# A change to a kernel

A Trainium2 kernel in raw Bass. Each change is traced through the code before it is run; then its result is given, and at the end why.

## The inputs

From the reference program:

~~~python
D_MODEL = 1024
BATCH = 1
SEQ = 256
DEPTH = 1
GRID_W = 64
CTX_LEN = 256
N_BRANCH = 3
BRANCH_WIDTH = D_MODEL // 2
POOL_WINDOWS = (2, 4, 8, 16)
POOL_GROUPS = len(POOL_WINDOWS)
POOL_GROUP_DIM = BRANCH_WIDTH // POOL_GROUPS
DIFF_HEAD_DIM = 64
DIFF_HEADS = BRANCH_WIDTH // (2 * DIFF_HEAD_DIM)
DIFF_V_DIM = 2 * DIFF_HEAD_DIM
DIFF_QK_WIDTH = DIFF_HEADS * 2 * DIFF_HEAD_DIM
DIFF_V_WIDTH = DIFF_HEADS * DIFF_V_DIM
ROPE_AXIS_FREQS = DIFF_HEAD_DIM // 4
ROPE_THETA = 10000.0
Q_BLOCK = 128
RWKV_HEAD = 64
RWKV_HEADS = BRANCH_WIDTH // RWKV_HEAD
RWKV_WIDTH = RWKV_HEADS * RWKV_HEAD
DECAY_LORA = 64
AAA_LORA = 64
GATE_LORA = 128
RWKV_SPLITS = (RWKV_WIDTH, RWKV_WIDTH, RWKV_WIDTH, 2 * DECAY_LORA, 2 * AAA_LORA, GATE_LORA)
RWKV_IN = 3 * RWKV_WIDTH + 2 * DECAY_LORA + 2 * AAA_LORA + GATE_LORA
IN_SPLITS = (BRANCH_WIDTH, DIFF_QK_WIDTH, DIFF_QK_WIDTH, DIFF_V_WIDTH, RWKV_IN, N_BRANCH * D_MODEL)
N_GROUPS = 4
EXPERTS_PER_GROUP = 8
TOP_K = 2
N_MOD = 6
def setup_inputs(seed=0):
    out = dict(first_inputs(seed))
    for name, value in second_inputs(seed + 1).items():
        if name != "x":
            out[name + "_2"] = value
    return out
def setup_inputs(seed=0):
    import zlib
    import numpy as np
    out = dict(_drawn_inputs(seed))
    spreads = {}
    factors = {'norm1_g': 2.801,
     'pool_scale': 2.903,
     'q_norm_g': 6.383,
     'k_norm_g': 5.819,
     'lambda_qk': 8.0,
     'subln_g': 4.424,
     'decay_w2': 4.473,
     'aaa_a2': 3.102,
     'k_k': 3.183,
     'gn_w': 6.814,
     'gn_b': 7.977,
     'mla_q_norm_2': 8.0,
     'mla_kv_norm_2': 8.0,
     'na_rel_bias_2': 28.394,
     'swa_sinks_2': 56.404}
    for name, (base, spread) in spreads.items():
        noise = np.random.default_rng([zlib.crc32(name.encode()), seed]).standard_normal(out[name].shape)
        drawn = base * np.exp(spread * noise) if base else spread * noise
        out[name] = jnp.asarray(drawn.astype(out[name].dtype))
    for name, factor in factors.items():
        out[name] = (out[name] * factor).astype(out[name].dtype)
    return out
~~~

## The kernel

This version passes the check below. Parts that the changes do not touch are left out, as marked.

~~~python
import math
from contextlib import ExitStack
import numpy as np
import concourse.bass as bass
from concourse import mybir
F32 = mybir.dt.float32
U32 = mybir.dt.uint32
I32 = mybir.dt.int32
ALU = mybir.AluOpType
ACT = mybir.ActivationFunctionType
AX = mybir.AxisListType.X
P = 128
# ... lines 13 to 23 left out
CH = 64
NCH = T // CH
NE, NG, EPG = 32, 4, 8
# ... lines 27 to 63 left out
def constants():
# ... lines 65 to 72 left out
    c["restart"] = np.tile((np.arange(T) % CH != 0).astype(np.float32), (P, 1))
# ... lines 74 to 76 left out
    for d in range(2):
        before = a < b if d == 0 else a > b
        upto = a <= b if d == 0 else a >= b
        after = a > b if d == 0 else a < b
        own = np.arange(P)[:, None] // 64 == d
        stack.append(np.concatenate([np.where(own, before & bd, before), upto], 1))
        diag.append(np.concatenate([after & bd, before & ~bd], 1))
# ... lines 84 to 94 left out
    for w in POOL_WINDOWS:
        lo = np.clip(np.arange(SEQ) - w // 2, 0, SEQ - 1)
        hi = np.clip(np.arange(SEQ) + w // 2 - 1, 0, SEQ - 1)
        cnt.append(1.0 / (hi - lo + 1))
# ... lines 99 to 151 left out
class Side:
    def __init__(self, nc, eng, name, full, back, chain, reads, named):
        self.nc, self.eng, self.name = nc, eng, name
        self.full, self.back, self.chain = full, back, chain
        self.reads, self.named = reads, named
# ... lines 157 to 160 left out
        if self.it is None or key not in self.step:
            return value
        return value + self.it * self.step[key]
    def take(self):
        bank, n = self.reads[self.n_read]
        self.n_read += 1
        self.eng.wait_ge(self.full, self.at("full", n))
        return bank
    def gives(self, ins):
        ins.then_inc(self.back, 1)
        self.n_back += 1
        self.eng.wait_ge(self.back, self.at("back_" + self.name, self.n_back))
    def given(self, ins):
        ins.then_inc(self.back, 1)
        self.n_back += 1
# ... lines 176 to 184 left out
def build(nc, dram, out):
    with ExitStack() as ctx:
# ... lines 187 to 217 left out
        banks = [ctx.enter_context(nc.psum_tensor(f"bank{i}", [P, 512], F32)) for i in range(8)]
# ... lines 219 to 235 left out
        full, chain = S("product_complete"), {n: S(f"{n}_step") for n in ("act", "dve")}
# ... lines 237 to 248 left out
        reads = {"act": [], "dve": []}
        tile_free = []
        act_s = Side(nc, nc.scalar, "act", full, back["act"], chain["act"], reads["act"], S)
        dve_s = Side(nc, nc.vector, "dve", full, back["dve"], chain["dve"], reads["dve"], S)
# ... lines 253 to 282 left out
        SC = {}
        for hh, (stack, power, seed) in enumerate(((15360, 20736, 23808), (16384, 21760, 24064))):
            SC[hh] = dict(
                SK=region(stack, 1024, "p (d j n) -> p d j n", d=2, j=4),
                MA=region(power, 512, "p (j n) -> p j n", j=4),
                Ad=region(power + 512, 256, "p (j n) -> p j n", j=4),
                Bo=region(power + 768, 256, "p (j n) -> p j n", j=4),
                Pt=region(seed, 256, "p (j n) -> p j n", j=4),
# ... lines 291 to 294 left out
        HALVES = (slice(0, 64), slice(64, 128))
# ... lines 296 to 298 left out
        def decay_of(step):
            c = chunks(step)
            at = small[:, c[0]:c[0] + 1]
            return bass.AP(at.tensor, at.offset, [at.ap[0], (4 * NCH + c[1] - c[0], 2), (NCH, 4), (0, 64)])
# ... lines 303 to 327 left out
        before, item_row = region(4936, NE), region(4968, SPARE + 1)
# ... lines 329 to 385 left out
        def keys_at(x):
            lo, hi = (512 * (x - 1), 4096 + 512 * (x - 1)) if x else (19456, 19968)
            at = region(lo, 1)
            return [bass.AP(at.tensor, at.offset + CH * z, [at.ap[0], (hi - lo, 2), (2 * CH, NCH // 2), (1, CH)]) for z in range(2)]
        def rate_and_key(x):
            return keys_at(x) if x < 4 else keys_at(x)[::-1]
        def key_pair(x, c):
            lo, hi = (512 * (x - 1), 4096 + 512 * (x - 1)) if x else (19456, 19968)
            return region((lo if c < NCH // 2 else hi) + 2 * CH * (c % (NCH // 2)), 2 * CH)
# ... lines 395 to 404 left out
        HALF = HALVES
        def diff_pairs():
            out = []
            for h in range(4):
                for qt in range(2):
                    qs = slice(qt * P, (qt + 1) * P)
                    out.append(pair(len(out), ATT, [(q_in[r, h, qs], k_in[r, h, :]) for r in HALF], T,
                                    [lambda x, h=h: v_in[:, x, h * P:(h + 1) * P]], w1a[:, h, qs], comb=True))
            return out
        def behind_zeros(part):
            return bass.AP(no_bias.tensor, no_bias.offset, [no_bias.ap[0], (part.offset - no_bias.offset, 2), (1, SEQ)])
        def even_pairs():
# ... lines 417 to 419 left out
            for hp in range(4):
                for i in range(4):
                    nk, qs = T if i >= 2 else CTX, slice(i * P, (i + 1) * P)
                    out.append(pair(len(out), base, [(qf[0:96, h, qs], kf[0:96, h, 0:nk]) for h in (2 * hp, 2 * hp + 1)],
                                    nk, heads(mv, hp), osb[:, hp, qs]))
            for hp in range(4):
                for i in range(4):
                    nk, qs = T if i >= 2 else CTX, slice(i * P, (i + 1) * P)
                    bias = [behind_zeros(nab[:, h, (i - 2) * SEQ:(i - 1) * SEQ]) for h in (2 * hp, 2 * hp + 1)] if i >= 2 else None
                    out.append(pair(len(out), base, [(naq[r, hp, qs], nak[r, hp, 0:nk]) for r in HALF],
# ... lines 430 to 432 left out
        def swa_pairs():
            out = []
            for j in range(8):
                for qt in range(2):
                    qs = slice(qt * P, (qt + 1) * P)
                    band = swa_c[:, qt * T:(qt + 1) * T].rearrange("p (s t) -> p s t", s=2)
                    out.append(pair(len(out), ATT2, [(oq[r, j, qs], okk[r, :]) for r in HALF], T,
# ... lines 440 to 457 left out
        def _(pe):
            st = {"n": 0, "rr": 0, "unit": 0, "loop": None, "banks": 8, "full": full, "back": back, "ring": ring_full, "free": tile_free}
            gave = {"act": 0, "dve": 0}
            last_user = [None] * 8
# ... lines 462 to 467 left out
            def job(reader, own=False):
                b = 7 if own else st["rr"] % st["banks"]
                st["rr"] += not own
                if last_user[b] is not None:
                    who, n = last_user[b]
                    pe.wait_ge(st["back"][who], at("back_" + who, n))
                return b, reader
            def done(j, last):
                b, reader = j
                last.then_inc(st["full"], 1)
                st["n"] += 1
                gave[reader] += 1
                last_user[b] = (reader, gave[reader])
                reads[reader].append((banks[b], st["n"]))
# ... lines 482 to 485 left out
            def unit(n=1):
# ... lines 487 to 492 left out
                if o + n == UPT:
                    st["free"].append(st["n"] + 1)
# ... lines 495 to 498 left out
            def mm(o, l, r, start, stop, **kw):
                return nc.tensor.matmul(o, l, r, start=start, stop=stop, **kw)
            def phase(k):
                if st["n"]:
                    pe.wait_ge(full, st["n"])
# ... lines 504 to 510 left out
            def modulation(g):
# ... lines 512 to 523 left out
                if k < KD - 1:
                    last.then_inc(full, 1)
# ... lines 526 to 538 left out
            def norm(name, sq, cols, halves=False, between=None, each=None):
# ... lines 540 to 548 left out
                if halves:
# ... lines 550 to 552 left out
                for k in range(KD):
                    pe.wait_ge(S("squared_" + name), k + 1)
                    last = sums(k, (2, 3) if halves else range(4))
# ... lines 556 to 578 left out
            def project(m_tiles, cols, reader, normed=None):
                n = cols.stop - cols.start
                for m in range(m_tiles):
                    j = job(reader)
# ... lines 583 to 621 left out
            def project_tok(reader, src=A, between=lambda i: None):
                w = [unit(4) for _ in range(KD)]
                st["free"][-2] = st["free"][-1] = st["n"] + 4
                for i in range(4):
                    j = job(reader)
# ... lines 627 to 630 left out
            def attention(name, pairs, between=lambda u: None):
# ... lines 632 to 634 left out
                for u in range(n + 3):
                    if u < n:
                        it = pairs[u]
                        js = [job("act"), job("act")]
                        last = [None, None]
                        for c in range(0, it["nk"], SEQ):
                            for x in range(2):
                                l, r = it["qk"][x]
                                last[x] = mm(banks[js[x][0]][:, c:c + SEQ], l, r[:, c:c + SEQ], True, True)
                        for x in range(2):
                            done(js[x], last[x])
                        scored[name].append(([reads["act"][-2], reads["act"][-1]], gave["act"]))
# ... lines 647 to 675 left out
            def turned_out(m):
# ... lines 677 to 684 left out
                marks.setdefault("turned_out", []).append((banks[j[0]], st["n"]))
            def ffn_down(n, name):
# ... lines 687 to 692 left out
                for m in range(KD // 2):
                    js = [None] * 7
                    for part, ks in enumerate(DOWN):
                        w = unit(UPT)
                        final = part == len(DOWN) - 1
# ... lines 698 to 701 left out
                        for x, (l, r, weights, tokens) in enumerate((
                                (lambda k: a(0, 0, k), x11, 0, 0), (lambda k: a(0, 1, k), x21, 0, 0), (s4, x22, 3, 0),
                                (s2, t2, 1, 2), (s3, t3, 2, 3), (s1, t1, 1, 1), (lambda k: a(1, 1, k), t4, 0, 4))):
                            if part == 0:
                                js[x] = job("dve")
                            if weights:
                                pe.wait_ge(S("weights_summed_" + name), 3 * tile + weights)
                            if tokens and m == 0:
                                pe.wait_ge(S("hidden_summed_" + name), 4 * part + tokens)
                            for k in ks:
                                last = mm(banks[js[x][0]][:, 0:q], l(k - ks[0]), r(k), k == 0, k == FH - 1)
                            if final:
                                done(js[x], last)
                        if not final:
                            last.then_inc(full, 1)
                            st["n"] += 1
                        marks["down_" + name].append(st["n"])
# ... lines 719 to 803 left out
            for x in range(8):
# ... lines 805 to 809 left out
                rooted.append(gave["act"])
# ... lines 811 to 818 left out
                if x >= 4:
# ... lines 820 to 824 left out
                    keys_rooted.append(gave["act"])
# ... lines 826 to 842 left out
            for part, (wname, src) in enumerate((("w2", u_w), ("a2", u_a))):
                for jt in range(4):
                    js = [job("act"), job("act")]
                    for d in range(2):
                        last = mm(banks[js[d][0]][:, :], sw1[wname][64 * d:64 * d + 64, jt * P:(jt + 1) * P],
                                  src[64 * d:64 * d + 64, :], True, True)
                        done(js[d], last)
                    marks["lora"][part, jt] = gave["act"]
                    second_slab(AT_LORA + 4 * part + jt)
            for jt in range(4):
                j = job("act")
                last = mm(banks[j[0]][:, 0:SEQ], sw1["g2"][:, jt * P:(jt + 1) * P], u_g, True, True)
                done(j, last)
            branch = [lambda k: pool_out[:, k, :], lambda k: att_out[:, k, :], lambda k: rwo[:, k, :]]
            marks["gated"] = {}
            def gated(m, n):
                j = job("act")
                for k in range(KD):
                    last = mm(banks[j[0]][:, 0:SEQ], unit(), A[:, k, LAT], k == 0, k == KD - 1)
                done(j, last)
                marks["gated"][m, n] = gave["act"]
                j = job("dve")
                for k in range(JT):
                    if n == 2 and m == 0:
                        pe.wait_ge(S("rwkv_out"), k + 1)
                    last = mm(banks[j[0]][:, 0:SEQ], unit(), branch[n](k), k == 0, k == JT - 1)
                done(j, last)
            pe.wait_ge(back["dve"], pooled)
            pe.wait_ge(S("heads_normed"), 4)
            for what, of in BEHIND:
                if what == "mods":
                    for g in of:
                        modulation(g)
                else:
                    for m in of:
                        gated(m, 0)
                        if m == EARLY - 2:
                            modulation_out()
                        gated(m, 1)
            phase(1)
            st["banks"] = 8
            def quad(o, l, r, start=True, stop=True):
                for hh in range(2):
                    h = slice(64 * hh, 64 * hh + 64)
                    last = mm(o[h], l[h], r[h], start, stop)
                return last
            def ar(d, jt, c):
                x = 4 * d + jt
                return ARL[:, x, c - 4, :] if c >= NCH // 2 else ARC[:, x, c, :]
            def stacks(step):
                two = 128 if step >= NCH // 2 else 64
                for d in range(2):
                    js = [job("dve"), job("dve")]
                    c = chunks(step)[d]
                    for jt in range(4):
                        both = key_pair(4 * d + jt, c)
                        for part in (d, 1 - d):
                            for hh, h in enumerate(HALVES):
                                b = banks[js[hh][0]][:, :].rearrange("p (j n) -> p j n", j=4)
                                ins = mm(b[HALVES[part], jt, 0:two], both[h, CH * part:CH * part + CH],
# ... lines 903 to 908 stand in the diff
                cs = chunks(step)
                tk = lambda c: slice(c * CH, (c + 1) * CH)
                ready = {}
                for d in range(2):
                    j = job("act")
                    for jt in range(4):
                        last = nc.tensor.transpose(banks[j[0]][:, jt * P:(jt + 1) * P], key_pair(4 * d + jt, cs[d]), ident)
                    done(j, last)
                for hh, h in enumerate(HALVES):
                    j = job("dve")
                    b = banks[j[0]][:, 0:256].rearrange("p (j n) -> p j n", j=4)
                    for jt in range(4):
                        for d in range(2):
                            last = mm(b[HALVES[d], jt, :], ar(d, jt, cs[d])[h, 0:64], key_pair(4 * d + jt, cs[d])[h, CH * d:CH * d + CH], True, True)
                    done(j, last)
                for first in ([cs[1]] if cs[0] == cs[1] + 1 else [cs[0] - 1, cs[1]]):
                    j = job("act")
                    for jt in range(4):
                        last = nc.tensor.transpose(banks[j[0]][:, jt * P:(jt + 1) * P],
                                                   region(17408 + 512 * jt + CH * first, 2 * CH), ident)
                    done(j, last)
                values = gave["act"]
                squared, seeded, keyed, mixed = {}, {}, {}, {}
                across = gave["dve"]
                if step not in AHEAD:
                    stacks(step)
                for level in range(5):
                    for hh in range(2):
                        w = SC[hh]
                        if level == 0:
                            pe.wait_ge(back["dve"], across - 1 + hh)
                            if step not in AHEAD:
                                pe.wait_ge(S("stack_in"), 2 * (step - AHEAD.stop) + hh + 1)
                        else:
                            pe.wait_ge(back["act"], squared[hh])
                        if level == 1:
# ... lines 945 to 950 stand in the diff
                            for jt in range(4):
                                last = quad(b[:, jt, :], w["MA"][:, jt, 64:128], w["Pt"][:, jt, :])
                            done(j, last)
                            seeded[hh] = gave["dve"]
                        if level < 4:
                            j = job("act")
                            b = banks[j[0]][:, :].rearrange("p (j n) -> p j n", j=4)
                            for jt in range(4):
                                for d, g in enumerate(HALVES):
                                    mk = w["SK"][g, d, jt, 0:64] if level == 0 else w["MA"][g, jt, 0:64]
                                    ak = w["Ad"][g, jt, :] if level == 0 else w["MA"][g, jt, 64:128]
                                    if level < 3:
                                        mm(b[g, jt, 0:64], ak, mk, True, True)
                                    last = mm(b[g, jt, 64:128], mk, ak, True, True)
                            done(j, last)
                            squared[hh] = gave["act"]
                    if level == 3 and step:
                        for hh, h in enumerate(HALVES):
                            pe.wait_ge(S("state_ready"), step)
                            pe.wait_ge(back["act"], keyed[hh])
                            j = job("dve")
                            b = banks[j[0]][:, 0:256].rearrange("p (j n) -> p j n", j=4)
                            for jt in range(4):
                                for d in range(2):
                                    last = mm(b[HALVES[d], jt, :], ar(d, jt, cs[d])[h, 0:64], wkv[h, d, jt, :], True, True)
                            done(j, last)
                    if level == 0:
                        pe.wait_ge(back["act"], values)
                        for hh in range(2):
                            j = job("act")
                            b = banks[j[0]][:, 0:256].rearrange("p (j n) -> p j n", j=4)
                            for jt in range(4):
                                for d in range(2):
                                    k = HALVES[1 - d]
                                    last = mm(b[HALVES[d], jt, :], SC[hh]["SK"][k, d, jt, 0:64], UV[d][k, jt, hh, :], True, True)
                            done(j, last)
                            keyed[hh] = gave["act"]
                by_unit = lambda j: banks[j[0]][:, :].rearrange("p (d j n) -> p d j n", d=2, j=4)
                by_tile = lambda j: banks[j[0]][:, 0:256].rearrange("p (j n) -> p j n", j=4)
                near, far, solved = {}, {}, {}
                for hh in range(2):
                    w = SC[hh]
                    pe.wait_ge(back["dve"], seeded[hh])
                    pe.wait_ge(back["act"], keyed[hh])
                    near[hh] = job("act")
                    for jt in range(4):
                        last = quad(by_tile(near[hh])[:, jt, :], w["Pt"][:, jt, :], w["X"][:, jt, :], jt == 0, jt == 3)
                    done(near[hh], last)
                    mixed[hh] = gave["act"]
                for hh in range(2):
                    w = SC[hh]
                    pe.wait_ge(back["act"], mixed[hh])
                    far[hh] = job("act")
                    for jt in range(4):
                        last = quad(by_tile(far[hh])[:, jt, :], w["Bo"][:, jt, :], w["MA"][:, jt, 0:64])
                    done(far[hh], last)
                    mixed[hh] = gave["act"]
                for hh in range(2):
                    w = SC[hh]
                    pe.wait_ge(back["act"], mixed[hh])
                    for jt in range(4):
                        for g in HALVES:
                            last = mm(by_tile(near[hh])[g, jt, :], w["Pt"][g, jt, :], w["MA"][g, jt, 64:128], False, True,
# ... lines 1014 to 1016 left out
                each = [(d, jt, hh, h) for d in range(2) for jt in range(4) for hh, h in enumerate(HALVES)]
# ... lines 1018 to 1031 left out
                if lat:
                    for d, jt, hh, h in each:
                        last = mm(y[h, d, jt, :], SC[hh]["SK"][:, d, jt, 64:128], UV[d][:, jt, hh, :], False, d + jt == 4)
# ... lines 1035 to 1068 left out
            js = [job("dve"), job("dve")]
            for k in range(KD):
                normed_in("n2", k, False, True)
                for i in range(2):
                    last = mm(banks[js[i][0]][:, 0:36], A[:, k, CTX + i * P:CTX + (i + 1) * P],
                              sw1["router"][:, k * 36:(k + 1) * 36], k == 0, k == KD - 1)
                    if k == KD - 1:
                        done(js[i], last)
# ... lines 1077 to 1107 left out
            def two_experts(reader, src, tiles):
                j = job(reader)
                for t in range(tiles):
# ... lines 1111 to 1116 left out
                    if t < tiles - 1:
                        last.then_inc(st["full"], 1)
# ... lines 1119 to 1188 left out
            st.update(n=PER["n"], unit=BODY * UPT, rr=0, full=full_x, back=back_x, ring=ring_x, free=free_x)
            gave.update(act=PER["act"], dve=PER["dve"])
            for x, who in enumerate(ORDER):
                last_user[x % 8] = (who, ORDER[:x + 1].count(who))
# ... lines 1193 to 1216 left out
            last_user[:] = [None] * 8
# ... lines 1218 to 1231 left out
            norm("n3", sq_b, slice(0, T), halves=True)
# ... lines 1233 to 1310 left out
            for x in range(9):
                project(1, slice(0, T) if x == 8 else LAT, "act", "n5" if x == 0 else None)
                copied.append(gave["act"])
# ... lines 1314 to 1336 left out
        def _(act):
# ... lines 1338 to 1344 left out
            def norm(name, sq, cols, after=None, halves=False, pairs=None):
                n = cols.stop - cols.start
                f(small[:, LM + 6:LM + 7], eps_c[:, 0:1], ACT.Sqrt)
                if halves:
                    a.signals(f(sq[:, :, 0:CTX], H[:, :, 0:CTX], ACT.Square), "context_squared")
                for k in range(KD):
                    if halves:
                        act.wait_ge(back["dve"], marks[after]["dve"] + k // 2 + 1)
                        a.signals(f(sq[:, k, LAT], H[:, k, LAT], ACT.Square), "squared_" + name)
                        continue
# ... lines 1355 to 1360 left out
                a.gives(f(rs_t[:, 0:n // 4], b[:, 0:n // 4], ACT.Sqrt, bias=eps_c[:, 0:1], scale=1.0 / D))
            def modulate(name, cols, shift):
                late = name == "n1"
                for k in range(KD):
                    if cols.start != 0 and k % 2:
                        continue
# ... lines 1367 to 1370 left out
                    if late and k % 2:
                        continue
# ... lines 1373 to 1379 left out
            def copies(n, dst, scale=1.0):
                for x in range(n):
                    b = a.take()
                    o = dst(x)
                    a.given(f(o, view(b, o), ACT.Copy, scale=scale))
# ... lines 1385 to 1390 left out
            def attention(name, pairs, between=lambda u: None):
                n = len(pairs)
                for u in range(n + 2):
# ... lines 1394 to 1403 left out
                    if 0 <= u - 2 < n:
                        it = pairs[u - 2]
                        for x in range(len(it["pv"])):
                            b = a.take()
                            a.given(f(it["t"][x][:, 0:it["nk"]], b[:, 0:it["nk"]], ACT.Copy))
# ... lines 1409 to 1413 left out
            def modulation(x):
                if x % KD == KD - 1:
                    b = a.take()
                    a.given(f(rs_t[:, :], b[:, :], ACT.Copy))
# ... lines 1418 to 1431 left out
            for x in range(8):
# ... lines 1433 to 1439 left out
                a.gives(f(rs2[:, x % 2, 0:n], b[:, 0:n], ACT.Sqrt, bias=eps_c[:, 2:3] if x < 4 else eps_c[:, 0:1],
# ... lines 1441 to 1457 left out
            act.wait_ge(S("lam_dots"), 1)
            f(small[:, LM + 2:LM + 4], small[:, LM:LM + 2], ACT.Exp).then_inc(S("lam_exp"), 1)
            attention("diff", diff_pairs(), second_slab)
            second_slab(AT_NORM - 1)
            act.wait_ge(S("diff_evac"), 1)
            for h in range(4):
                a.signals(f(w1b[:, h, :], w1a[:, h, :], ACT.Square), "diff_sq")
            for h in range(4):
                b = a.take()
                a.given(f(dstd[:, h, :], b[:, 0:SEQ], ACT.Sqrt, bias=eps_c[:, 0:1], scale=1.0 / P))
            act.wait_ge(S("shifted"), 1)
            a.signals(f(u_w, u_w, ACT.Tanh), "lora_in")
            a.signals(f(u_g, u_g, ACT.Sigmoid), "lora_in")
            for h in range(4):
                second_slab(AT_NORM + h)
            for part, (dst, bias) in enumerate(((LW, "w0"), (AG, "a0"))):
                for jt in range(4):
                    for x in (jt, 4 + jt):
                        if part == 1 and x in (4, 5):
                            act.wait_ge(S("heads_normed"), 2 * (x - 3))
                        b = a.take()
                        a.given(f(dst[:, x, :], b[:, :], ACT.Sigmoid, bias=Q(bias, x)))
                    second_slab(AT_LORA + 4 * part + jt)
            for jt in range(4):
                b = a.take()
                a.given(f(g_out[:, jt, :], b[:, 0:SEQ], ACT.Copy))
            def early(lo, hi):
                for i in range(lo, hi):
                    gated(i // 2, i % 2)
                    if i in (3, 7):
                        modulation(LEFT[-KD - 1] if i == 3 else LEFT[-1])
            early(0, TAKEN[0])
            for x in range(8):
                act.wait_ge(S("cumulated"), x + 1)
                f(dch[:, x, :], tots[:, x, :], ACT.Exp, scale=LOG_DECAY)
                f(e1, cumt, ACT.Exp, scale=LOG_DECAY)
                f(e2, e4, ACT.Exp, scale=LOG_DECAY)
                a.signals(f(e3, cumt, ACT.Exp, scale=-LOG_DECAY), "exps")
                early(TAKEN[x], TAKEN[x + 1])
            barrier(a, "", 1)
            for step in range(NCH):
                cs = chunks(step)
                for d in range(2):
                    b = a.take()
                    a.given(f(BK[d], b[:, :].rearrange("p (j n) -> p j n", j=4), ACT.Copy))
                turned_values = lambda: a.take()[:, :].rearrange("p (j h n) -> p j h n", j=4, h=2)
                b = turned_values()
                ins = f(UV[0][HALVES[1]], b[HALVES[1]], ACT.Copy)
                if cs[0] != cs[1] + 1:
                    a.given(ins)
                    b = turned_values()
# ... lines 1509 to 1514 stand in the diff
                    if level == 0:
                        for hh in range(2):
                            b = a.take()[:, 0:256].rearrange("p (j n) -> p j n", j=4)
                            a.given(f(SC[hh]["X"], b, ACT.Copy))
                for part in range(2):
                    for hh in range(2):
                        b = a.take()[:, 0:256].rearrange("p (j n) -> p j n", j=4)
                        a.given(f(SC[hh]["MA"][:, :, 64 * part:64 * part + 64], b, ACT.Copy))
                for hh in range(2):
                    b = a.take()[:, 0:256].rearrange("p (j n) -> p j n", j=4)
                    f(UV[0][HALVES[0], :, hh, :], b[HALVES[0]], ACT.Copy)
                    a.given(f(UV[1][HALVES[1], :, hh, :], b[HALVES[1]], ACT.Copy))
                if step in (4, 5):
                    b = a.take()[:, :].rearrange("p (d j n) -> p d j n", d=2, j=4)
                    f(ysum[:, cs[0] - 4, :, :], b[:, 0, :, :], ACT.Copy)
                    a.given(f(ysum[:, cs[1] - 4, :, :], b[:, 1, :, :], ACT.Copy))
            gated(EARLY, 0)
            act.dma_start(xtok2, dram["xin2"]).then_inc(S("x2_in"), 16)
            act.wait_ge(S("y_var"), 1)
            a.signals(f(small[:, GNC:GNC + 16], small[:, GNC:GNC + 16], ACT.Sqrt, bias=eps_c[:, 1:2], scale=1.0 / 64),
                      "y_std")
            gated(EARLY, 1)
            for n in range(2):
                gated(EARLY + 1, n)
            for m in range(KD):
                gated(m, 2)
            norm("n2", sq_m, LAT, after="res_n2")
            modulate("n2", LAT, mod1[:, 48:64])
            for k2 in range(4):
                b = a.take()
                a.given(f(H[:, 2 * k2:2 * k2 + 2, 0:CTX], b[:, :].rearrange("p (k t) -> p k t", k=2), ACT.Copy))
            f(small[:, LM + 6:LM + 7], eps_c[:, 0:1], ACT.Exp)
            for half in range(2):
                for i in range(2):
                    b = a.take()
                    a.given(f(tok2[:, i, half * 512:(half + 1) * 512], b[:, :], ACT.Copy))
                if half == 0:
                    act.wait_ge(S("group_max"), 1)
                    for i in range(2):
                        ins = f(r8[:, 180 + 4 * i:184 + 4 * i], logit[:, i, 0:4], ACT.Exp, bias=r8[:, 168 + i:169 + i],
                                accum_out=r8[:, 170 + i:171 + i])
                    ins.then_inc(S("group_exp"), 1)
            act.wait_ge(S("top_two"), 1)
            f(r8[:, 174:176], r8[:, 172:174], ACT.Exp).then_inc(S("top_exp"), 1)
            act.dma_start(sw[:, 0:SW2_W], dram["sw2"]).then_inc(S("small_in"), 16)
            for half in range(2):
                b = a.take()
                a.given(f(hte[:, half * 512:(half + 1) * 512], b[:, :], ACT.Copy))
            b = a.take()
            a.given(f(sgl, b[:, :], ACT.Silu))
            for k in range(0, DENSE, 2):
                b = a.take()
                a.given(f(A[:, k, :], b[:, :], ACT.Copy))
            b = a.take()
            a.given(f(actT, b[:, :], ACT.Copy))
            b = a.take()
            a.given(f(yex[:, 0:512], b[:, :], ACT.Copy))
            b = a.take()
            a.given(f(hte[:, 512:1024], b[:, :], ACT.Copy))
            n_rounds = rounds(act)
            outer = a.n_back
            a.full, a.back, a.n_back = full_x, back_x["act"], PER["act"]
            with nc.scalar.Fori(0, n_rounds) as it:
                a.it, a.step = it, {"full": PER["n"], "back_act": PER["act"], "back_dve": PER["dve"]}
# ... lines 1579 to 1581 left out
                a.given(f(actT, b[:, :], ACT.Copy))
                b = a.take()
                a.given(f(hte[:, 512:1024], b[:, :], ACT.Copy))
                b = a.take()
                a.given(f(yex[:, 0:512], b[:, :], ACT.Copy))
            a.it = None
            a.full, a.back, a.n_back = full, back["act"], outer
            act.wait_ge(back_x["act"], n_rounds * PER["act"] + PER["act"])
            act.wait_ge(back["act"], a.n_back)
            norm("n3", sq_b, slice(0, T), after="experts_out", halves=True)
# ... lines 1592 to 1597 left out
            for x in range(2):
                b = a.take()
                a.gives(f(mla_rk if x else rs_t[:, :], b[:, :], ACT.Sqrt, bias=eps_c[:, 0:1],
                          scale=1.0 / (256 if x == 0 else 128)))
            copies(3, lambda i: nav[:, 1 + i, :])
            for h in range(0, 8, 2):
                b = a.take()
                a.given(f(qf[0:96, h, :], b[0:96, :], ACT.Copy, scale=96 ** -0.5))
            copies(1, lambda j: pair_first[0], 64 ** -0.5)
            for h in range(8):
                b = a.take()
                a.given(f(kf[0:64, h, :], b[0:64, :], ACT.Copy))
            copies(1, lambda j: pair_first[1], 64 ** -0.5)
            copies(1, lambda j: pair_first[0])
            for i in range(4):
                b = a.take()
                a.given(f(mv[:, i, :], b[:, :], ACT.Copy))
# ... lines 1615 to 1621 left out
            def ffn(n, name):
                q = n // 2
                for m in range(FT):
                    z = fbufs[n][m % 2]
                    b = a.take()
                    a.given(f(z[:, 7, :], b[:, 0:q], ACT.Copy))
# ... lines 1628 to 1643 left out
            for m in range(KD // 2):
                b, n = marks["turned_out"][m]
                act.wait_ge(full, n)
# ... lines 1647 to 1653 left out
            for i in range(2):
                f(res[:, i, 0:512].rearrange("p (m c) -> p m c", m=2), A[:, 4 * i:4 * i + 2, 0:CTX], ACT.Copy,
# ... lines 1656 to 1661 left out
        def _(dve):
# ... lines 1663 to 1681 left out
            def norm(name, cols, m, part, g=None):
                n = cols.stop - cols.start
                late = name == "n1"
                def coefficients():
                    sc = m[:, 16 * part:16 * part + 16]
# ... lines 1687 to 1696 left out
                if late:
                    for k in range(KD):
                        ins = tt(A[:, k, cols], H[:, k, cols], spread[:, 0:n], MUL)
                    v.gives(ins)
# ... lines 1701 to 1708 left out
                for k in range(KD + 1):
# ... lines 1710 to 1717 left out
                    if y < 0 or not both and y % 2 == 0:
                        continue
# ... lines 1720 to 1727 left out
                    else:
                        at = 16 * (part - 1) + c
                        ins = ts(z, z, coef[:, c:c + 1], m[:, at:at + 1], MUL, ADD)
                    ins.then_inc(S(("normed_ctx_" if both else "normed_odd_") + name), 1)
            def attention(name, pairs, between=lambda u: None):
                n = len(pairs)
                for u in range(n + 4):
# ... lines 1735 to 1739 left out
                    if u < n:
# ... lines 1741 to 1745 left out
                        for x, (b, count) in enumerate(scored[name][u][0]):
                            dve.wait_ge(full, count)
# ... lines 1748 to 1776 left out
            def rotate(dst, cos, sin, tmp, name=None, rows=slice(0, P)):
# ... lines 1778 to 1780 left out
                v.gives(tt(tmp, b, sin, MUL))
# ... lines 1782 to 1793 left out
            for g, w in enumerate(POOL_WINDOWS):
# ... lines 1795 to 1830 left out
            def shift(m):
# ... lines 1832 to 1844 left out
                v.gives(stt(out=ds[:, :, 0:SEQ - 1], in0=ss[:, :, 1:SEQ], scalar=Q("mu1", m),
# ... lines 1846 to 1878 left out
            def gated(m, n):
# ... lines 1880 to 1883 left out
                if n == 0:
                    v.gives(ins)
                else:
                    v.gives(ins)
# ... lines 1888 to 1913 left out
            for x in range(8):
# ... lines 1915 to 1918 left out
                v.does(V.tensor_copy(tots[:, x, :], c3[:, :, CH - 1]))
                if d == 0:
                    ins = tt(e4, cumt, lw, SUB)
                else:
                    v.does(tt(l3, tots[:, x, :].unsqueeze(2).broadcast_to((P, NCH, CH)), c3, SUB))
# ... lines 1924 to 1940 left out
            for jt in range(4):
                v.does(V.tensor_copy(rk_t[:, jt, :], RKs[:, jt, :]))
            barrier(v, "", 1)
            bc = lambda mk: mk.unsqueeze(1).broadcast_to((mk.shape[0], 4, mk.shape[1]))
            j4 = lambda b, n=512: b[:, 0:n].rearrange("p (j n) -> p j n", j=4)
            def masked(d, hh, b, lo, hi):
                return tt(SC[hh]["SK"][:, d, :, lo:hi], j4(b)[:, :, lo:hi], bc(C("stack")[:, d * P + lo:d * P + hi]), MUL)
            def crossing(d, hh, b):
                g = HALVES[d]
                return tt(SC[hh]["Bo"][g], j4(b)[g, :, 0:64], bc(C("diag")[g, 64:128]), MUL)
            def stacks(step):
                held = []
                for d in range(2):
                    for hh in range(2):
                        b = v.take()
                        if step in AHEAD:
                            masked(d, hh, b, 0, 64 if step < NCH // 2 else 128)
                            v.given(crossing(d, hh, b))
                        else:
                            ins = masked(d, hh, b, 0, 64)
                            if d == 1:
                                ins.then_inc(S("stack_in"), 1)
                            held.append((d, hh, b))
                return held
            held = stacks(0)
            for step in range(NCH):
                cs = chunks(step)
                for hh in range(2):
                    b = v.take()
                    v.given(tt(SC[hh]["Ad"], j4(b, 256), bc(C("diag")[:, 0:64]), MUL))
                masks = v.n_back
                if step not in AHEAD:
                    held = stacks(step)
                for d, hh, b in held[0:2]:
                    masked(d, hh, b, 64, 128)
                    v.given(crossing(d, hh, b))
                if step in AHEAD:
                    dve.wait_ge(back["dve"], masks)
                else:
                    dve.wait_ge(S("stack_in"), 2 * (step - AHEAD.stop) + 2)
                for hh in range(2):
                    for d, g in enumerate(HALVES):
                        ins = tt(SC[hh]["Pt"][g], SC[hh]["SK"][g, d, :, 0:64], bc(id2[g]), ADD)
                    ins.then_inc(S("seed_in"), 1)
                for d, hh, b in held[2:4]:
                    masked(d, hh, b, 64, 128)
                    v.given(crossing(d, hh, b))
                if step:
                    dve.wait_ge(back["dve"], summed)
                    tt(wkv, wkv, decay_of(step - 1), MUL).then_inc(S("state_ready"), 1)
                dve.wait_ge(S("seed_in"), 2 * step + 2)
# ... lines 1992 to 1998 stand in the diff
                            v.given(tt(SC[hh]["X"], SC[hh]["X"], j4(b, 256), ADD))
                if step < NCH // 2:
                    held = stacks(step + 1)
                if step < NCH - 1:
                    b = v.take()[:, :].rearrange("p (d j n) -> p d j n", d=2, j=4)
                    if step:
                        dve.wait_ge(S("state_ready"), step)
                        v.given(tt(wkv, wkv, b, ADD))
                    else:
                        v.given(V.tensor_copy(wkv, b))
                    summed = v.n_back
                if step >= 6:
                    b = v.take()[:, :].rearrange("p (d j n) -> p d j n", d=2, j=4)
                    dve.wait_ge(back["act"], marks["y"])
                    for d in range(2):
                        y = ysum[:, cs[d] - 4, :, :]
                        ins = tt(y, y, b[:, d, :, :], ADD)
                    v.gives(ins)
            y16 = sw[:, 0:1024].rearrange("p (x n) -> p x n", x=16)
            mean, var = small[:, GNC + 16:GNC + 32], small[:, GNC:GNC + 16]
            b16 = lambda z: z.unsqueeze(2).broadcast_to((P, 16, 64))
            v.does(V.tensor_reduce(mean, y16, AX, ADD))
            v.does(ts(mean, mean, 1.0 / 64, None, MUL))
            v.does(tt(y16, y16, b16(mean), SUB))
            v.does(tt(ysq, y16, y16, MUL))
            v.signals(V.tensor_reduce(var, ysq, AX, ADD), "y_var")
            gated(EARLY, 0)
            dve.wait_ge(S("y_std"), 1)
            v.does(V.reciprocal(var, var))
            v.signals(tt(y16, y16, b16(var), MUL), "y_normed")
            gated(EARLY, 1)
            for half in range(2):
                b = v.take()[:, :].rearrange("p (j t) -> p j t", j=2)
                for x in range(2):
                    jt = 2 * half + x
                    ins = ts(rwo[:, jt, :], b[:, x, :], Q("gn_w", jt), Q("gn_b", jt), MUL, ADD)
                v.gives(ins)
            for jt in range(4):
                b = v.take()
                v.gives(tt(bon[:, 0:SEQ], b[:, 0:SEQ], u_v[:, jt, LAT], MUL))
                v.does(tt(rwo[:, jt, :], rwo[:, jt, :], bon[:, 0:SEQ], ADD))
                v.signals(tt(rwo[:, jt, :], rwo[:, jt, :], g_out[:, jt, :], MUL), "rwkv_out")
            for n in range(2):
                gated(EARLY + 1, n)
            for m in range(KD):
                gated(m, 2)
            def residual(m, part, cols, x=None):
                n = cols.stop - cols.start
                for k in range(KD):
                    b = v.take()
                    if cols.start == 0:
                        c = 16 * part + 2 * k
# ... lines 2051 to 2054 left out
                    else:
                        c = 16 * part + 2 * k
# ... lines 2057 to 2063 left out
            part = r8[:, 56:120].rearrange("p (i e g) -> p i e g", i=2, e=EPG)
# ... lines 2065 to 2074 left out
            for i in range(2):
                b = v.take()
                v.gives(V.tensor_copy(logit[:, i, :], b[:, 0:36]))
# ... lines 2078 to 2085 left out
            v.does(tt(part, logit[:, :, 4:36].rearrange("p i (g e) -> p i e g", g=NG),
                      oh.unsqueeze(2).broadcast_to((P, 2, EPG, NG)), MUL))
            v.does(V.tensor_reduce(le8, part, AX, ADD))
# ... lines 2089 to 2110 left out
            v.gives(V.tensor_copy(lcol[0:NE, 0:1], b[0:NE, 64:65]))
            v.does(ts(p32, p32, -1.0, None, ADD))
            def chosen(pair, to, weighted):
                for i in range(2):
                    for x in range(2):
                        c = slice(SLOTS * x, SLOTS * (x + 1))
                        at = bass.ds(pair * 2 + x, 1)
# ... lines 2118 to 2133 left out
            v.gives(ts(lcol[:, 5:6], b[:, 34:35], 1.0, None, MAX))
# ... lines 2135 to 2165 left out
            v.gives(V.tensor_copy(gateT[0:NE, :], b[0:NE, SEQ:2 * SEQ]))
# ... lines 2167 to 2181 left out
            v.gives(V.tensor_copy(item_expert[0:1, :], b[0:1, 4 * n:5 * n]))
            v.does(V.tensor_copy(lane(lane_start[0:1, :].unsqueeze(1))[:, 0, :], item_row[0:1, :]))
            v.signals(V.memset(small[:, LM + 5:LM + 6], 0.0), "spare_listed")
            def lanes_at(pair):
                return [dve.value_load(lane_start[0:1, bass.ds(pair * 2 + x, 1)], min_val=0, max_val=ROUTES)
                        for x in range(2)]
            def lanes_filled(starts):
                for x in range(2):
                    row = At[:, bass.ds(starts[x], (DENSE - 1) * T + SLOTS)]
                    rows = bass.AP(row.tensor, row.offset, [row.ap[0], (T, DENSE), (1, SLOTS)],
# ... lines 2192 to 2207 left out
            v.full, v.back, v.n_back = full_x, back_x["dve"], PER["dve"]
# ... lines 2209 to 2213 left out
            with nc.vector.Fori(0, n_rounds) as it:
                v.it, v.step = it, {"full": PER["n"], "back_act": PER["act"], "back_dve": PER["dve"]}
                now, then = (dve.value_load(order[0:1, bass.ds(it + x, 1)], min_val=1, max_val=FIRST + SPARE)
# ... lines 2217 to 2231 left out
            v.full, v.back, v.n_back = full, back["dve"], outer
# ... lines 2233 to 2245 left out
            def weights_summed(name, m, part):
# ... lines 2247 to 2250 left out
                if part == 0:
# ... lines 2252 to 2258 left out
            def pair_outputs(m):
# ... lines 2260 to 2266 left out
                v.gives(plus(u2, b[:, CTX:T], u1))
# ... lines 2268 to 2272 left out
                v.gives(plus(c22, b[:, CTX:T], u3))
# ... lines 2274 to 2284 left out
            v.gives(V.tensor_copy(krt, b[:, :]))
# ... lines 2286 to 2335 left out
            def add_pair(n, name, m, mod):
# ... lines 2337 to 2344 left out
                v.gives(V.tensor_copy(u1, got()))
                v.gives(tt(u2, u1, got(), ADD))
                v.gives(tt(u6, u1, got(), ADD))
# ... lines 2348 to 2350 left out
                v.gives(tt(u6, u6, b, ADD))
                v.gives(tt(u4, u3, got(), ADD))
                b = got()
                v.does(tt(u6, u6, b, ADD))
                v.gives(tt(u3, u4, b, ADD))
                add(0, 1, u6)
                add(1, 1, u3)
                v.gives(tt(u1, u4, got(), SUB))
# ... lines 2359 to 2366 left out
            def down(n, name, mod):
# ... lines 2368 to 2370 left out
                for d in range(KD // 2 * parts):
                    if d < parts:
                        hidden_summed(n, name, DOWN[d])
                    if d + 1 < KD // 2 * parts:
                        if d > 0:
                            dve.wait_ge(full, done[d - 1])
# ... lines 2377 to 2382 left out
            def ffn(n, name, normed, mod):
# ... lines 2384 to 2396 left out
                for m in range(FT):
# ... lines 2398 to 2402 left out
                    v.gives(tt(z[:, 0:5:4, :], p1, two(b), ADD))
# ... lines 2404 to 2407 left out
                    v.gives(tt(z[:, 3, :], z[:, 5, :], b[:, q:n], ADD))
# ... lines 2409 to 2411 left out
                    v.gives(tt(z[:, 2, :], z[:, 5, :], b[:, q:n], SUB))
# ... lines 2413 to 2436 left out
        def _(sp):
# ... lines 2438 to 2442 left out
            def straight(lo, hi):
                for t in range(lo, hi):
                    if t >= RING:
                        sp.wait_ge(full, tile_free[t - RING])
# ... lines 2447 to 2456 left out
            for t in range(PRE - RING, PRE):
                sp.wait_ge(full, tile_free[t])
                first_round(t % RING)
            def again(i, before, tile):
                sp.wait_ge(full_x, before * PER["n"] + (free_x[i] - PER["n"]))
                sp.dma_start(slots_x[i], w[bass.ds(tile, 1)].rearrange("a p n -> (a p) n")).then_inc(ring_x[i], 16)
            for i in range(BODY):
                sp.wait_ge(full, free_first[i])
# ... lines 2465 to 2471 left out
            with nc.sync.Fori(0, n_spare) as it:
                expert = sp.value_load(item_expert[0:1, bass.ds(it, 1)], min_val=0, max_val=NE - 1)
# ... lines 2474 to 2487 left out
def pack(inputs):
# ... lines 2489 to 2517 left out
    def ffn(l):
# ... lines 2519 to 2523 left out
        for m in range(KD // 2):
            for ks in DOWN:
                tile = np.zeros((2, 2, 4, P, P), np.float32)
                tile[:, :, 0:len(ks)] = dn[2 * m:2 * m + 2, :, ks.start:ks.stop]
                out.append(tile.reshape(UPT, P, P))
# ... lines 2529 to 2589 left out
~~~

## The check

Each version is built for the chip and then run in the instruction-level simulator with its race detector on. The run must end, and the outputs must be finite and agree with the reference within bounds. A version can fail by a data race, a semaphore race, a deadlock, NaN or inf, wrong values, a read of memory that it has not written, or a refusal by the build. The simulator fills memory that was never written with NaN and refuses most reads of bytes that still belong to an earlier tile. The race detector takes semaphore waits and drains, with what follows from them, as order. Queue order serves between TensorE's matmuls and transposes, except in the row-tile case below; on another engine it does not order a compute instruction's write after an earlier compute instruction's read, whatever the distance. It also counts as data races, when nothing orders them, two engines on one PSUM bank and 32-partition quadrant, reads included; two matmuls from different row tiles of one tiling mode into one bank and quadrant; and two Pool instructions in which different Q7 cores both read or both write the same 16 partitions, the cores being counted from each operand's start partition. A wait on an engine's compute instruction covers its earlier compute instructions. Most reads of SBUF or PSUM bytes last written under another tensor's name are refused, padding included.

## Change 1, to the kernel above

~~~diff
--- before.py
+++ after.py
@@ -903,6 +903,9 @@
                                          ar(d, jt, c)[h, 0:two], True, True)
                                 if jt == 3 and part == 1 - d:
                                     done(js[hh], ins)
+            def power_and_seed(hh, g, jt):
+                power, seed = SC[hh]["MA"][g, jt, 0:64], SC[hh]["Pt"][g, jt, :]
+                return bass.AP(power.tensor, power.offset, [power.ap[0], (seed.offset - power.offset, 2), (1, CH)])
             stacks(0)
             for step in range(NCH):
                 lat = step >= NCH // 2
@@ -945,6 +948,21 @@
                             pe.wait_ge(S("seed_in"), 2 * step + hh + 1)
                         elif level > 1:
                             pe.wait_ge(back["dve"], seeded[hh])
+                        if level in (1, 2):
+                            js = [job("act"), job("act")]
+                            b = banks[js[0][0]][:, :].rearrange("p (j x n) -> p j x n", j=4, x=2)
+                            ba = banks[js[1][0]][:, 0:256].rearrange("p (j n) -> p j n", j=4)
+                            for jt in range(4):
+                                for g in HALVES:
+                                    last = mm(b[g, jt, :, :], w["MA"][g, jt, 64:128], power_and_seed(hh, g, jt), True, True)
+                                    lower = mm(ba[g, jt, :], w["MA"][g, jt, 0:64], w["MA"][g, jt, 64:128], True, True)
+                            done(js[0], last)
+                            gave["dve"] += 1
+                            reads["dve"].append((banks[js[0][0]], st["n"]))
+                            seeded[hh] = gave["dve"]
+                            done(js[1], lower)
+                            squared[hh] = gave["act"]
+                            continue
                         if level > 0:
                             j = job("dve")
                             b = banks[j[0]][:, 0:256].rearrange("p (j n) -> p j n", j=4)
@@ -1509,6 +1527,11 @@
                 a.given(f(UV[1][HALVES[0]], b[HALVES[0]], ACT.Copy))
                 for level in range(4):
                     for hh in range(2):
+                        if level in (1, 2):
+                            halves = [a.take()[:, 0:512 >> part].rearrange("p (j n) -> p j n", j=4) for part in range(2)]
+                            for part, b in enumerate(halves):
+                                a.given(f(SC[hh]["MA"][:, :, 64 * part:64 * part + 64], b[:, :, 0:64], ACT.Copy))
+                            continue
                         b = a.take()[:, :].rearrange("p (j n) -> p j n", j=4)
                         lo = 0 if level < 3 else 64
                         a.given(f(SC[hh]["MA"][:, :, lo:128], b[:, :, lo:128], ACT.Copy))
@@ -1992,7 +2015,7 @@
                 for level in range(1, 5):
                     for hh in range(2):
                         b = v.take()
-                        v.gives(tt(SC[hh]["Pt"], SC[hh]["Pt"], j4(b, 256), ADD))
+                        v.gives(tt(SC[hh]["Pt"], SC[hh]["Pt"], j4(b)[:, :, 64:128] if level < 3 else j4(b, 256), ADD))
                     if level == 3 and step:
                         for hh in range(2):
                             b = v.take()
~~~

### Trace

1. Hunks in order.
 - `power_and_seed(hh, g, jt)`: builds an SBUF operand of two 64-column blocks, `MA[g, jt, 0:64]` and `Pt[g, jt, :]`.
 - PE, levels 1 and 2: two act jobs `js` replace one dve and one act job; view `b` is a whole bank, `ba` is 256 columns of the next; `reads["dve"]` and `gave["dve"]` are extended by hand; `continue` skips the old body.
 - ACT, levels 1 and 2: two takes, then two copies into `MA[:, :, 0:64]` and `MA[:, :, 64:128]`.
 - DVE, levels 1 and 2: the addend is `j4(b)[:, :, 64:128]` in place of the first 256 columns.

2. Operand of hunk 1. For hh=0, `power` is region 20736 (j stride 128) and `seed` is 23808 (j stride 64). The step is 3072 at jt=0 and 3072 + 192 - 384 = 2880 at jt=3. For hh=1, it is 24064 - 21760 = 2304 at jt=0 and 2112 at jt=3. Does the step leave the partition? Both views use the same `g`, so the partition part of the offset cancels, and the step is a plain element step inside one region space. The Trainium skill says later dims are element steps along the partition with a 16-bit step field; 3072 fits. Partitions come from `power.ap[0]` alone. The definition of `region` is left out, but every such view in `SC` comes from it. The operand is legal as far as the lines show.

3. Arithmetic of the products. Before, level 1 gave DVE `quad(..., MA[64:128], Pt)`, that is ak as stationary times Pt, and gave ACT `mm(b[..0:64], ak, mk)` and `mm(b[..64:128], mk, ak)`. Now one matmul has stationary `MA[g, jt, 64:128]` = ak and moving [mk | Pt], so columns x=0 hold ak.T@mk and x=1 hold ak.T@Pt. `lower` has stationary mk and moving ak. These are the same three products. Layout: 4 x 2 x 64 = 512 fp32, exactly one 2 KiB bank; each matmul writes 128 columns on 64 partitions. DVE's slice `j4(b)[:, :, 64:128]` picks x=1 of each j, and ACT's `b[:, :, 0:64]` picks x=0. The second ACT view is `0:512 >> 1` = 256 columns with n=64, matching `ba`. Values agree.

4. Flags and row tiles. Each matmul has start and stop True, into columns no other open group uses, and nothing accumulates later in these banks during the level. Halves g=0 and g=1 write different partition quadrants, so the two row tiles do not meet in one bank and quadrant. Nothing wrong here.

5. Counters. Take level 1, hh=0, with `full` at N and act and dve counts at A and V. `done(js[0], last)` makes full N+1, `gave["act"]` A+1, and appends (bank0, N+1) to the act reads. Then `gave["dve"]` becomes V+1 and (bank0, N+1) goes to the dve reads; `seeded[0]` = V+1. `done(js[1], lower)` makes full N+2 and act A+2; `squared[0]` = A+2. ACT takes twice and gives twice: A+2. DVE takes once and gives once: V+1. Both lists stay in consumption order for hh=1 and for level 2. For each hh, the old body still uses one dve and one act job at level 3, and one dve job at level 4, as the readers expect. No count drifts and no wait is unreachable.

6. SBUF overwrites. Does ACT overwrite `MA[0:64]` while `lower` still reads it? The list `halves` performs both takes before either copy, so ACT has waited for N+2, the completion of the last `lower`. TensorE matmuls complete in program order by the Trainium skill, so all readers are finished. DVE overwrites Pt after N+1, which `last` carries; `last` is the final reader of Pt (the `lower` matmuls read only MA). PE at level 2 waits `back["act"]` for `squared[hh]` and `back["dve"]` for `seeded[hh]`. These closings hold.

7. PSUM reads of the shared bank. Before, DVE and ACT had separate jobs, hence separate banks. Now bank0 has two readers. ACT: `a.given(f(SC[hh]["MA"][:, :, 0:64], b[:, :, 0:64], ACT.Copy))` after waiting full >= N+2. DVE: `v.gives(tt(SC[hh]["Pt"], SC[hh]["Pt"], j4(b)[:, :, 64:128] ..., ADD))` after waiting full >= N+1. Both cover all 128 partitions, so all four quadrants of one bank.
 Is there an order between them? ACT in this branch waits on nothing but `full`; `take` has no other wait, and `given` does not wait. `full` reaches N+2 through PE's own matmuls, none of which waits on DVE's V+1 between the two increments. So DVE's read does not precede ACT's. In the other direction, DVE waits only on `full` N+1 and on its own `back["dve"]`; nothing carries ACT's A+1 to it. The extra `lower` wait delays ACT by roughly one matmul, which is a matter of time and not an order.
 The Trainium skill says two engines on one bank and quadrant collide, reads against reads included and at disjoint columns too; the check counts exactly that as a data race. This is met at step 0, level 1, hh=0, and in all 8 steps, twice per level.

8. Bank reuse. `last_user[bank0]` is set by `done` as ("act", A+1) only; the hand-written dve line does not touch it. A later job in bank0 waits for ACT's copy, not through that record for DVE's. Could PE overwrite before DVE reads? Level 2 waits for `seeded` of level 1 and level 3 for that of level 2, before their matmuls, and eight banks rotate; the reuse after level 1 hh=0 comes past a `seeded` wait. That side seems covered by those waits, but it does not order the two readers of step 7.

9. Weighing. Shapes, products, counts and SBUF order hold, and no build rule seems broken. The concurrent reading of one bank by ScalarE and VectorE is unordered on every schedule and lies in the first step of the loop, ahead of any comparison of values. The expected outcome is a data race reported as a PSUM bank conflict.

Verdict before the run: it fails with a data race (chance of passing: 4 in 100).

### Result

The version failed with a data race.

~~~text
PsumBankConflict: PSUM bank conflict (core 0): Activation READ(bank0) and the earlier DVE READ(bank0) both use PSUM bank 0, partitions 0-31, and nothing orders them: the earlier instruction is DVE instruction #397 and engine Activation is only synchronized with DVE instructions through #394.
Prior Instruction I-12605 : DVE TensorTensor wait:S[product_complete]>=241 out=[dt.float32@arena_set+23808:[[25344, 128], [1, 256]]] in=[dt.float32@arena_set+23808:[[25344, 128], [1, 256]], dt.float32@bank0_set+64:[[512, 128], [128, 4], [1, 64]]] op=AluOpType.add  update:S[dve_gave_back]++1
Current Instruction I-10136 : ACT Activation wait:S[product_complete]>=242 out=[dt.float32@arena_set+20736:[[25344, 128], [128, 4], [1, 64]]] in=[dt.float32@bank0_set:[[512, 128], [128, 4], [1, 64]], 0, 1, 0] func=ActivationFunctionType.Copy  update:S[act_gave_back]++1
~~~

## Trying a fix

Step 7 found this: DVE #397, waiting for 241, and the ACT copy, waiting for 242, read bank0 unordered, ACT knowing DVE only through #394. The copy must wait for the `seeded` count, at levels 1 and 2 alike. Waiting in ACT also puts DVE's read behind `last_user`.

~~~diff
--- before.py
+++ after.py
@@ -961,4 +961,5 @@
                             reads["dve"].append((banks[js[0][0]], st["n"]))
                             seeded[hh] = gave["dve"]
+                            marks.setdefault("seed_shared", {})[step, level, hh] = gave["dve"]
                             done(js[1], lower)
                             squared[hh] = gave["act"]
@@ -1530,4 +1531,5 @@
                         if level in (1, 2):
                             halves = [a.take()[:, 0:512 >> part].rearrange("p (j n) -> p j n", j=4) for part in range(2)]
+                            act.wait_ge(back["dve"], marks["seed_shared"][step, level, hh])
                             for part, b in enumerate(halves):
                                 a.given(f(SC[hh]["MA"][:, :, 64 * part:64 * part + 64], b[:, :, 0:64], ACT.Copy))
~~~

ACT now reads the shared bank only after DVE's add has completed, and a later matmul into that bank waits for the ACT copy and so for both readers. No count changes. DVE's add needs only `full` and earlier work, so the new wait closes no cycle. What remains is a fault hidden behind the first, such as the two-block operand's reach or a left-out line that affects `marks`; neither looks likely. Chance of passing: 88 in 100.

The patched version passed the check.

The run confirms that the added wait removes the conflict and brings no deadlock or wrong value; the patched version was not run on a chip. The patch cures the fault and keeps the merged product whole. It gives up the overlap of ACT's copies with DVE's add. The copy out of `ba` needs no such order, yet stands behind the wait too. Issuing it first was not run: its increment would then be the one that `last_user` records for the shared bank, so the reuse of that bank would rest on the `squared` waits instead.

## Why change 1 failed

The rule that decides stands in the check and on the Trainium skill's PSUM page: two engines on one bank and 32-partition quadrant collide, read against read and disjoint columns included. Before the change, one `job("dve")` and one `job("act")` gave each reader a bank of its own. The page reports error 1004 and wrong data for ScalarE and VectorE reads that overlap in time, so a run on a chip can go wrong; this kernel on a chip: not run.

The trace in hindsight. The forecast before the first run was right. Step 7 decided it: it set the waits N+1 and N+2 side by side and found no edge from DVE to ACT or back. The printed waits make N equal to 240. Recounted: the operand steps 3072, 2880, 2304 and 2112, the 512-column bank, and the counts V+1 and A+2 all hold. Step 7's "all 8 steps" rests on `T`, whose line is left out; the failing run shows one pair. Step 2 rests on the left-out `region`. Step 8's gap in `last_user` was covered by the `seeded` waits; in the patched version ACT's copy follows DVE's read, so the record for ACT covers both readers.

To carry over. When matmul products for two engines are merged into one PSUM bank and the readers share a 32-partition quadrant of it, check that the waits order the two readers themselves: waits on the producer's count alone do not, unless the producer had waited for the one reader before it issued the matmul whose count the other waits for, and disjoint columns or read-only access do not help.
